# A change to a kernel

A Trainium2 kernel in raw Bass. Each change is traced through the code before it is run; then its result is given, and at the end why.

## The inputs

From the reference program:

~~~python
D_MODEL = 1024
BATCH = 1
SEQ = 128
DEPTH = 2
DEC_BATCH = 1
DEC_SEQ = 256
PAST_LEN = 128
GRID_W = 64
N_MOD = 9
FFN_HIDDEN = 2816
NORM_EPS = 1e-6
GLA_HEADS = 6
GLA_DK = 32
GLA_DV = 64
GLA_QK = GLA_HEADS * GLA_DK
GLA_WIDTH = GLA_HEADS * GLA_DV
GLA_RANK = 16
GLA_TAU = 16.0
GLA_CHUNK = 64
GLA_COLS = 2 * GLA_QK + 2 * GLA_WIDTH + 2 * GLA_RANK
HY_WIDTH = 256
HY_BANDS = 16
HY_EMB = 1 + 2 * HY_BANDS
HY_HIDDEN = 64
HY_CONV_W = 3
HY_TARGET = 1e-2
HY_FAST = 0.3
HY_SLOW = 1.5
HY_COLS = 3 * HY_WIDTH
RW_HEADS = 6
RW_N = 64
RW_WIDTH = RW_HEADS * RW_N
RW_DECAY_RANK = 32
RW_AAA_RANK = 32
RW_GATE_RANK = 64
RW_LN_EPS = 64e-5
RW_COLS = 3 * RW_WIDTH + 2 * RW_DECAY_RANK + RW_AAA_RANK + RW_GATE_RANK
MIX_WIDTH = GLA_WIDTH + HY_WIDTH + RW_WIDTH
IN_COLS = GLA_COLS + HY_COLS + RW_COLS
kernel_name = 'hymba_gla_hyena_rwkv7_flow_backbone_step'
~~~

The reference program's inputs, by name, type and shape:

~~~text
x_prompt: float32 [1, 128, 1024]
x_sample: float32 [1, 256, 1024]
state_gla: float32 [1, 2, 2, 6, 32, 64]
state_rwkv: float32 [1, 2, 2, 6, 64, 64]
c: float32 [1, 1024]
c_ctx: float32 [1024]
ada_w: float32 [2, 1024, 9216]
ada_b: float32 [2, 9216]
ffn1_norm: float32 [2, 1024]
ffn1_w_in: float32 [2, 1024, 5632]
ffn1_w_out: float32 [2, 2816, 1024]
mix_norm: float32 [2, 1024]
mix_w_in: float32 [2, 1024, 3264]
mix_w_out: float32 [2, 1024, 1024]
gla_alpha_w2: float32 [2, 2, 16, 192]
gla_alpha_b: float32 [2, 2, 192]
gla_norm: float32 [2, 64]
hy_conv_w: float32 [2, 3, 768]
hy_conv_b: float32 [2, 768]
hy_w1: float32 [2, 33, 64]
hy_b1: float32 [2, 64]
hy_w2: float32 [2, 64, 64]
hy_b2: float32 [2, 64]
hy_freq: float32 [2, 2, 64]
hy_w3: float32 [2, 64, 512]
hy_bias: float32 [2, 256]
rw_mu: float32 [2, 1312]
rw_w0: float32 [2, 2, 384]
rw_w2: float32 [2, 2, 32, 384]
rw_a0: float32 [2, 384]
rw_a2: float32 [2, 32, 384]
rw_g2: float32 [2, 64, 384]
rw_k_k: float32 [2, 384]
rw_k_a: float32 [2, 384]
rw_r_k: float32 [2, 6, 64]
rw_ln_w: float32 [2, 384]
rw_ln_b: float32 [2, 384]
ffn2_norm: float32 [2, 1024]
ffn2_w_in: float32 [2, 1024, 5632]
ffn2_w_out: float32 [2, 2816, 1024]
final_norm: float32 [1024]
~~~

## The kernel

This version passes the check below. Parts that the changes do not touch are left out, as marked.

~~~python
import math
from contextlib import ExitStack
import numpy as np
import concourse.bass as bass
from concourse import mybir
D_MODEL, DEPTH, N_MOD, FFN = 1024, 2, 9, 2816
CTX, LAT, GRID_W = 128, 256, 64
TOK = CTX + LAT
KT = D_MODEL // 128
C = 64
NCH = TOK // C
PADT = TOK + 4
GLA_H, GLA_DK, GLA_DV, GLA_RANK, GLA_TAU = 6, 32, 64, 16, 16.0
# ... lines 14 to 16 left out
RW_H, RW_N = 6, 64
# ... lines 18 to 21 left out
NORM_EPS, RW_LN_EPS = 1e-6, 64e-5
# ... lines 23 to 61 left out
class Steps:
    def __init__(self, names):
        self.names = names.split()
        self.at = 0
        assert len(set(self.names)) == len(self.names)
    def __getitem__(self, name):
        return self.names.index(name) + 1
    def step(self, name):
        assert self.names[self.at] == name, (self.names[self.at], name)
        self.at += 1
        return 1
def build(nc, x_in, cond, ada_w, ada_b, w1_in, w1_out, mix_in, mix_out, w2_in, w2_out, gains, final_gain, chan, lowrank_a,
# ... lines 74 to 77 left out
    stack = ExitStack()
    names = [0]
    def sb(scope, name, shape, dt=F32):
        names[0] += 1
        return scope.enter_context(nc.sbuf_tensor(f"{name}_{names[0]}", shape, dt))
# ... lines 83 to 85 left out
    with stack:
        X = sb(stack, "x", [128, KT, TOK])
        CST = sb(stack, "const", [128, NCONST])
        MOD = sb(stack, "mod", [128, 3, 3, KT, 2])
        ADB = sb(stack, "ada_bias", [128, DEPTH * N_MOD * KT])
        SCN = sb(stack, "cond_silu", [128, KT, 32])
        EPS = sb(stack, "eps", [128, 2])
        AFF = sb(stack, "norm_scale", [128, 3, KT, 2])
        GATE = sb(stack, "gate", [128, 3, KT, 2])
        GAIN = sb(stack, "gain", [128, 3, KT])
        CHN = sb(stack, "chan", [128, NCHAN])
        DRV = sb(stack, "derived", [128, 25])
        LRA = sb(stack, "lowrank_a", [128, GLA_QK + RW_W])
        LRW = sb(stack, "lowrank_w", [128, RW_W])
        PS = stack.enter_context(nc.psum_tensor("ps", [128, 8 * 512], F32))
        N_SEMS = 39
        SETS = [[stack.enter_context(nc.semaphore(f"{name}{i}")) for i in range(N_SEMS)] for name in "st"]
        SEMS = list(SETS[0])
        SIX = sb(stack, "six_heads", [128, 96])
        WARM = sb(stack, "root_warm", [128, 4])
        numbers = [[sem.num for sem in one] for one in SETS]
        SET_RANGES = [range(min(one), max(one) + 1) for one in numbers]
        assert all(len(one) == N_SEMS for one in SET_RANGES)
        def cst(name, lo=0, hi=None, p0=0, p1=128):
            a, b = CONST[name]
            return CST[p0:p1, a + lo:(b if hi is None else a + hi)]
        def bank(b, n=512, p0=0, p1=128):
            return PS[p0:p1, b * 512:b * 512 + n]
# ... lines 114 to 130 left out
        NEXT = [stack.enter_context(nc.semaphore(f"next{i}")) for i in range(2)]
        GAINS = stack.enter_context(nc.semaphore("gains"))
# ... lines 133 to 273 left out
        class Inverse:
            def __init__(self, scope, sems):
                self.std_done, self.inverse_done, self.spread_done, self.kept = sems
                self.STD = sb(scope, "std", [128, 128])
# ... lines 278 to 281 left out
            def inverse(self, dve):
                nc.vector.memset(self.ALL[:, TOK:WIDE], 1.0)
                dve.wait_ge(self.std_done, 1)
                nc.vector.reciprocal(self.RSTD[ROOTS, :], self.STD[ROOTS, :]).then_inc(self.inverse_done, 1)
# ... lines 286 to 383 left out
        def first_stage(following, buffers):
            load_done, cond_done, x_done, sq_done, acc_done, silu_done, pad_done, mod_done = SEMS[0:8]
            with ExitStack() as scope, nc.Block() as block:
# ... lines 387 to 437 left out
                @block.vector
                def _(dve):
                    nc.vector.memset(SCN[:, :, :], 0.0).then_inc(pad_done, 1)
                    nc.vector.memset(SIX[:, :], 0.0).then_inc(pad_done, 1)
                    nc.vector.memset(EPS[:, 0:1], NORM_EPS)
                    nc.vector.memset(EPS[:, 1:2], RW_LN_EPS).then_inc(pad_done, 1)
                    dve.wait_ge(sq_done, 1)
                    nc.vector.tensor_copy(ACC[:, :], SQ[:, 0, :]).then_inc(acc_done, 1)
                    for dt in range(1, KT - 1):
                        dve.wait_ge(sq_done, dt + 1)
                        dve.wait_ge(acc_done, dt)
                        nc.vector.tensor_tensor(ACC[:, :], ACC[:, :], SQ[:, dt, :], ALU.add).then_inc(acc_done, 1)
# ... lines 450 to 457 left out
                    scale(0).then_inc(mod_done, 1)
# ... lines 459 to 470 left out
        def scale(i):
# ... lines 472 to 478 left out
        def derived_parameters(dve, done):
# ... lines 480 to 482 left out
            nc.vector.tensor_scalar(DRV[:, 22:25], CHN[:, CH["k_a"]:CH["k_a"] + 3], -1.0, 1.0, ALU.mult, ALU.add).then_inc(done, 1)
# ... lines 484 to 494 left out
        ROOTS = slice(0, 96)
# ... lines 496 to 531 left out
        def ffn_stage(lay, which, w_in, w_out, w_mixo, buffers, following=(), ada_sets=0, MO=None):
# ... lines 533 to 543 left out
            with ExitStack() as scope, nc.Block() as block:
# ... lines 545 to 554 left out
                SIL = sb(scope, "silu", [128, 2, TOK])
# ... lines 556 to 615 left out
                def _(act):
# ... lines 617 to 658 left out
                    def out_quad(k, last):
# ... lines 660 to 666 left out
                        for j in range(4):
# ... lines 668 to 683 left out
                            if ends and last and j == 1:
                                act.wait_ge(gain_done, 16)
                                for dt in range(2):
                                    nc.scalar.activation(SIL[:, dt, :], X[:, dt, :], ACT.Identity, scale=FG[:, dt:dt + 1]).then_inc(head_scaled, 1)
# ... lines 688 to 697 left out
                def add_squares(dve, tiles):
                    for dt in tiles:
                        dve.wait_ge(sq_done, dt + 1)
                        if dt:
                            if dt > 1:
                                dve.wait_ge(acc_done, dt - 1)
                            nc.vector.tensor_tensor(NACC[:, :], MO[:, 0, :] if dt == 1 else NACC[:, :], MO[:, dt, :], ALU.add).then_inc(acc_done, 1)
                @block.vector
                def _(dve):
                    W.count_ready(dve, W.rest_ready, 2)
                    if which == 0 and not ada_sets:
                        scale(1).then_inc(derive_done, 1)
                        gate(0).then_inc(derive_done, 1)
                    if g1:
                        scale(2).then_inc(derive_done, 1)
# ... lines 713 to 736 left out
                    if g1:
# ... lines 738 to 741 left out
                        if O:
                            dve.wait_ge(GAINS, 16 * lay + 32)
                            scale(0).then_inc(derive_done, 1)
                    R.inverse(dve)
                    def in_pair(k, last):
# ... lines 747 to 775 left out
                        if ada_sets and last:
                            ADA.add_bias(dve, TURNED_MIX, ADA_NORM, ADA_TO, 1, mod_done)
                            dve.wait_ge(mod_done, 3)
                            scale(1).then_inc(mod_done, 1)
# ... lines 780 to 800 left out
                    def add_next(k, slot):
# ... lines 802 to 804 left out
                        else:
                            dve.wait_ge(nsum_done, k)
                            nc.vector.tensor_tensor(NACC[:, :], NACC[:, :], NSQ[:, slot, :], ALU.add).then_inc(nsum_done, 1)
                    in_pairs(dve, in_pair)
                    peeled(dve, N_OUT // 4, out_quad)
                    if ends:
                        dve.wait_ge(root_done, 1)
                        nc.vector.reciprocal(R.RSTD[ROOTS, :], R.STD[ROOTS, :]).then_inc(final_done, 1)
# ... lines 813 to 917 left out
        def mix_in_stage(lay, P, PR, TG, AL, MO, buffers, following, hyena_at, A):
# ... lines 919 to 921 left out
            AC = Steps("sin1 sin2 spec_h0 spec_h1 zt")
            DV = Steps("a1 n1 m1 r1 s1 t1 clip1 c0 d0 e0 c1 c2 d1 d2 e1 e2 a2 n2 m2 r2 s2 t2 clip2 c3 c4 d3 d4 e3 e4 c5 d5 e5 z w0 w1 filt "
# ... lines 924 to 927 left out
            with ExitStack() as scope, nc.Block() as block:
# ... lines 929 to 966 left out
                def _(act):
# ... lines 968 to 984 left out
                    for n, u in enumerate(UNITS):
                        if n == 6:
                            act.wait_ge(hpe_done, PE["spec_h"])
                            for s in range(2):
                                for q in range(2):
                                    last = nc.scalar.activation(HS[:, 2 * s + q, :], bank(4 + 2 * s + q), ACT.Copy)
                                last.then_inc(hact_done, AC.step(f"spec_h{s}"))
                        if n == 7:
                            act.wait_ge(hpe_done, PE["zt"])
                            nc.scalar.activation(ZT[:, :, :], PS[:, 2048:2048 + 3 * HY_W].rearrange("p (t c) -> p t c", c=HY_W), ACT.Copy)\
                                .then_inc(hact_done, AC.step("zt"))
# ... lines 996 to 1005 left out
                        if n in (1, 3):
                            i = (n + 1) // 2
                            act.wait_ge(hdve_done, DV[f"clip{i}"])
                            nc.scalar.activation(H[i - 1], H[i - 1], ACT.Sin).then_inc(hact_done, AC.step(f"sin{i}"))
# ... lines 1010 to 1015 left out
                def _(dve):
                    def wait_own(name):
                        dve.wait_ge(hdve_done, DV[name])
                    def tap(i, name, at):
# ... lines 1020 to 1024 left out
                        op.then_inc(hdve_done, DV.step(f"{name}{i}"))
# ... lines 1026 to 1034 left out
                    def turns(i):
# ... lines 1036 to 1042 left out
                        nc.vector.tensor_scalar(u, bank(3 + i, TOK, 0, HY_HID), chn("hy_b", i - 1, 0, HY_HID),
                                                chn("hy_f", i - 1, 0, HY_HID), ALU.add, ALU.mult).then_inc(hdve_done, DV.step(f"a{i}"))
                        wait_own(f"a{i}")
                        nc.vector.tensor_scalar(RN, u, 1.0 / TWO_PI, magic, ALU.mult, ALU.add)\
                            .then_inc(hdve_done, DV.step(f"n{i}"))
                        wait_own(f"n{i}")
                        nc.vector.tensor_scalar(RN, RN, magic, None, ALU.subtract).then_inc(hdve_done, DV.step(f"m{i}"))
                        for part, name in ((p1, "r"), (p2, "s"), (p3, "t")):
                            dve.wait_ge(hdve_done, DV[f"{name}{i}"] - 1)
                            nc.vector.scalar_tensor_tensor(u, RN, -part, u, ALU.mult, ALU.add)\
                                .then_inc(hdve_done, DV.step(f"{name}{i}"))
                        wait_own(f"t{i}")
                        nc.vector.tensor_scalar(u, u, 3.1415925, -3.1415925, ALU.min, ALU.max).then_inc(hdve_done, DV.step(f"clip{i}"))
                    def taps():
# ... lines 1057 to 1060 left out
                        nc.vector.tensor_tensor(WH[:, :, 0, :], src[:, :, 0, :], win, ALU.mult).then_inc(hdve_done, DV.step("w0"))
                        nc.vector.tensor_tensor(WH[:, :, 1, :], src[:, :, 1, :], winb, ALU.mult).then_inc(hdve_done, DV.step("w1"))
                        wait_own("w1")
                        nc.vector.tensor_tensor(EO[:, :, 0, :], WH[:, :, 0, :], WH[:, :, 1, :], ALU.add)
                        nc.vector.tensor_tensor(EO[:, :, 1, :], WH[:, :, 1, :], WH[:, :, 0, :], ALU.subtract).then_inc(hdve_done, DV.step("filt"))
                    def spectrum(s):
                        dve.wait_ge(hact_done, AC[f"spec_h{s}"])
# ... lines 1068 to 1071 left out
                        for i, (z, h) in enumerate(((zc, he), (zs, ho), (zs, he), (zc, ho))):
                            nc.vector.tensor_tensor(PRD[:, i, :], z, h, ALU.mult).then_inc(hdve_done, DV.step("p" + "abcd"[i] + str(s)))
                        wait_own(f"pd{s}")
                        nc.vector.tensor_tensor(YS[:, 2 * s, :], PRD[:, 0, :], PRD[:, 1, :], ALU.add)
                        nc.vector.tensor_tensor(YS[:, 2 * s + 1, :], PRD[:, 2, :], PRD[:, 3, :], ALU.subtract).then_inc(hdve_done, DV.step(f"y{s}"))
                    def hyena_out():
# ... lines 1078 to 1081 left out
                        last.then_inc(hdve_done, DV.step("yb"))
# ... lines 1083 to 1086 left out
                        last.then_inc(hdve_done, DV.step("out"))
# ... lines 1088 to 1120 left out
                    for n in range(N_MIX):
# ... lines 1122 to 1130 left out
                        if n == 4:
                            wait_own("e5")
                            nc.vector.tensor_tensor(Z[:, :, :], UC[:, 0:2, :], UC[:, 2:4, :], ALU.mult).then_inc(hdve_done, DV.step("z"))
# ... lines 1134 to 1155 left out
                def _(pe):
                    def filter_layer(i):
# ... lines 1158 to 1160 left out
                        if i == 2:
                            pe.wait_ge(hact_done, AC["sin1"])
                            mm(bank(5, TOK, 0, HY_HID), HW[0:64, 64:128], H[0]).then_inc(hpe_done, PE.step("h2"))
                        if i == 3:
                            pe.wait_ge(hact_done, AC["sin2"])
# ... lines 1166 to 1168 left out
                    def filter_spectrum():
                        pe.wait_ge(hdve_done, DV["filt"])
# ... lines 1171 to 1178 left out
                    def signal_to_tokens():
                        pe.wait_ge(hdve_done, DV["z"])
                        pe.wait_ge(hact_done, AC["spec_h1"])
# ... lines 1182 to 1186 left out
                    def signal_spectrum(s):
                        pe.wait_ge(hact_done, AC["zt"])
# ... lines 1189 to 1196 left out
                    def signal_back():
                        pe.wait_ge(hdve_done, DV["y1"])
# ... lines 1199 to 1247 left out
        class Pair:
            EARLY = ("loww0 loww low kk kspread".split(), "kx2 sig0 sigw siga kt e1 e2 kstd".split(), "cum km rk kfloor kinv kk bn".split())
            def __init__(self, place, sems, lay, pr, banks, shared, PR, TG, AL, MO, shared_free=None):
                self.load_done, self.pe_done, self.act_done, self.dve_done, self.pool_done = sems
                self.lay, self.pr, self.TG, self.AL, self.shared_free = lay, pr, TG, AL, shared_free
                self.b0, self.b1, self.b2, self.b3 = *banks, shared
                self.r, self.k, self.v = (PR[:, pr + 3 * i, 0:TOK] for i in range(3))
                z2 = range(2)
                self.made = ((), (), ())
                self.bg = self.b0
                self.PE = Steps("loww0 loww low kk kspread g vt bonus nat0 nat1 gram00 gram01 gram02 gram10 gram11 gram12 " +
                                " ".join(f"s{i}_{z}" for i in ("1", "2") for z in z2) + " s2q_0 s2q_1 s3_0 s3q_0 s3_1 s3q_1 " +
# ... lines 1260 to 1270 stand in the diff
                self.SIG = place("sig_w", [128, 2, TOK])
                self.CUM = place("cum", [128, 2, TOK])
# ... lines 1273 to 1278 left out
                self.BT = place("bk_tok", [128, 2, NCH, 2, RW_N])
                self.UV = place("uv", [128, 2, NCH, 2, RW_N])
                self.ST = place("state_t", [128, 2, 4, RW_N])
                self.DEC = place("chunk_decay", [128, 4, 4])
                self.NRM = self.E3[ROOTS, 1, 0:128]
# ... lines 1284 to 1298 left out
            def pair_banks(self, z):
                return (self.b2, self.b3) if z else (self.b0, self.b1)
# ... lines 1301 to 1304 left out
            def gram_banks(self, z, b):
                first = (3 * z + b) * 2 % 3
                second = (first + 1) % 3
                both = PS[:, self.b0 * 512:self.b0 * 512 + 1536].rearrange("p (b x) -> p b x", x=512)
# ... lines 1309 to 1311 left out
            def act_step(self, last, name):
                last.then_inc(self.act_done, self.AC.step(name))
            def dve_step(self, last, name):
# ... lines 1315 to 1320 stand in the diff
            def begin_early(self):
                self.late = self.part(True)
                self.PE, self.AC, self.DV = self.part(False)
            def begin_late(self, sems):
# ... lines 1325 to 1327 left out
                self.late[2] = Steps(" ".join(["st_init", "ab0", "ab1", "r", "bon", "bl"] + names[names.index("d0"):]))
                self.PE, self.AC, self.DV = self.late
            def in_banks(self, b0, b1, b2, bank_of_gate):
                self.b0, self.b1, self.b2, self.bg = b0, b1, b2, bank_of_gate
            def after_pe(self, eng, name):
                if name not in self.made[0]:
                    eng.wait_ge(self.pe_done, self.PE[name])
            def after_act(self, eng, name):
                if name not in self.made[1]:
                    eng.wait_ge(self.act_done, self.AC[name])
            def after_dve(self, eng, name):
                if name not in self.made[2]:
                    eng.wait_ge(self.dve_done, self.DV[name])
            def after_pool(self, eng, name):
                eng.wait_ge(self.pool_done, self.PL[name])
# ... lines 1343 to 1354 left out
            def pe_key_rank(self, pe):
                at = self.pr * 128
                if self.b2 == self.b0:
                    self.after_act(pe, "sigw")
                self.pe_step(mm(bank(self.b2, TOK), LRA[0:32, GLA_QK + at:GLA_QK + at + 128], self.AL[:, :]), "low")
            def pe_gate(self, pe):
                at = self.pr * 128
                self.after_act(pe, "sigw")
                self.pe_step(mm(bank(self.bg, TOK), LRW[64:128, at:at + 128], self.TG[64:128, :]), "g")
            def pe_norm(self, pe):
                self.after_act(pe, "siga" if self.b1 == self.b2 else "sigw")
                self.pe_step(head_sums(self.b1, self.KX2), "kk")
            def pe_turn_v(self, pe):
                self.after_act(pe, "siga")
                for c, e in PROBS:
                    last = mm(bank(self.b2, TOK)[half(1 - e), c * C:c * C + C], self.v[:, c * C:c * C + C],
# ... lines 1371 to 1377 stand in the diff
                self.after_dve(pe, "rk")
                self.pe_step(mm(bank(self.bg, TOK), cst("heads"), self.RK), "bonus")
            def pe_nat(self, pe, z):
                if z == 0:
                    self.after_act(pe, "first")
                    self.after_dve(pe, "ab0")
                    b_nat, b_turned = self.b0, self.b1
                else:
                    self.after_act(pe, "vt")
                    self.after_dve(pe, "ab1")
                    b_nat, b_turned = self.b2, self.b0
# ... lines 1389 to 1510 left out
            def pe_mean(self, pe):
                self.after_act(pe, "o")
                self.pe_step(mm(bank(self.b0, TOK), cst("heads"), self.O), "mu")
            def pe_var(self, pe):
# ... lines 1515 to 1521 stand in the diff
                    nc.gpsimd.tensor_copy(self.AR[:, z, :, 2, :], cst("istack").unsqueeze(1).to_broadcast([128, NCH // 2, C]))
                self.pool_step(nc.gpsimd.memset(self.UV[:, :, :, :, :].rearrange("p z c e v -> p (z c e v)"), 0.0), "identity")
            def pool_decay(self, pool):
                self.after_act(pool, "e1")
                starts = self.E1[:, 1, 0:TOK:C]
                ends = self.E1[:, 0, C - 1:TOK:C]
                nc.gpsimd.tensor_copy(self.DEC[:, 0:2, 0], ends[:, 0:2])
# ... lines 1529 to 1534 stand in the diff
                                                       cst("istack").unsqueeze(1).to_broadcast([128, NCH, C]), ALU.add), f"q{z}")
            def act_square(self, act):
                self.act_step(nc.scalar.activation(self.KX2, self.k, ACT.Square, scale=self.chn("k_k")), "kx2")
            def act_decay_rates(self, act, z):
                self.after_pe(act, ("loww0", "loww")[z])
                self.act_step(nc.scalar.activation(self.SIG[:, z, :], bank((self.b0, self.b1)[z], TOK), ACT.Sigmoid, bias=self.chn("w0", 3 * z)),
                              ("sig0", "sigw")[z])
            def act_key_rate(self, act):
                self.after_pe(act, "low")
                self.act_step(nc.scalar.activation(self.AA, bank(self.b2, TOK), ACT.Sigmoid, bias=self.chn("a0")), "siga")
            def act_key_factor(self, act):
                self.after_act(act, "siga")
                at = 22 + self.pr
                self.act_step(nc.scalar.activation(self.KM, self.AA, ACT.Identity, scale=self.chn("k_a"), bias=DRV[:, at:at + 1]), "kt")
            def act_gate(self, act):
                self.after_pe(act, "g")
                self.act_step(nc.scalar.activation(self.G2, bank(self.bg, TOK), ACT.Copy), "g")
            def act_key_root(self, act):
                self.after_dve(act, "kfloor")
                self.act_step(nc.scalar.activation(self.NRM, self.NRM, ACT.Sqrt), "kstd")
# ... lines 1555 to 1575 left out
            def act_inverse(self, act, i, z):
# ... lines 1577 to 1579 left out
                self.act_step(nc.scalar.activation(dst[:, z, :, :], bank(bb if i == 6 else ba, TOK).rearrange("p (c t) -> p c t", t=C), ACT.Copy),
                              f"s{i}_{z}")
            def put_u(self, copy, t, e):
                for z in range(2):
                    cs = [c for zz, s, c in chunks(t) if zz == z]
                    n = len(cs)
                    src = bank(self.b2)[half(e), (2 * z + 2 - n) * 64:(2 * z + 2) * 64].rearrange("p (n v) -> p n v", v=RW_N)
                    last = copy(self.UV[half(e), z, cs[0]:cs[-1] + 1:max(cs[-1] - cs[0], 1), e, :], src)
                return last
            def act_u(self, act, t):
                self.after_pe(act, f"u{t}")
                self.act_step(self.put_u(nc.scalar.copy, t, 1), f"u{t}")
            def act_o(self, act):
                load_root_table(1 + self.pr)
                self.after_pe(act, "o3")
                self.act_step(nc.scalar.activation(self.O, bank(self.b1, TOK), ACT.Copy), "o")
# ... lines 1596 to 1604 stand in the diff
                self.dve_step(nc.vector.memset(self.ST[:, 0, 0:4:2, :], 0.0), "st_init")
            def dve_key_floor(self, dve):
                self.after_pe(dve, "kk")
                self.dve_step(nc.vector.tensor_scalar(self.NRM, bank(self.b1, 128, 0, 96), 1e-24, None, ALU.max), "kfloor")
            def dve_keys(self, dve):
                self.after_act(dve, "kt")
                self.tt(self.KM, self.k, self.KM, ALU.mult, "km")
                self.after_dve(dve, "km")
                self.dve_step(nc.vector.scalar_tensor_tensor(self.RK, self.r, self.chn("r_k"), self.KM, ALU.mult, ALU.mult), "rk")
            def dve_decay_sums(self, dve):
                self.after_act(dve, "sigw")
                nc.vector.tensor_tensor_scan(self.CUM[:, 0, :], cst("scan", 0, TOK), self.SIG[:, 0, :], 0.0, ALU.mult, ALU.add)
                self.dve_step(nc.vector.tensor_tensor_scan(self.CUM[:, 1, ::-1], cst("scan", TOK, 2 * TOK)[:, ::-1], self.SIG[:, 1, ::-1], 0.0,
                                                           ALU.mult, ALU.add), "cum")
            def dve_key_inverse(self, dve):
                self.after_act(dve, "kstd")
                self.dve_step(nc.vector.reciprocal(self.NRM, self.NRM), "kinv")
# ... lines 1622 to 1698 left out
            def dve_state(self, dve, t):
# ... lines 1700 to 1704 left out
                else:
                    self.after_dve(dve, f"st{t - 1}")
                src = bank(self.b0)[:, 256:512].rearrange("p (m v) -> p m v", v=64)[:, ms, :]
                self.tt(self.TMP[:, ms, :], src, self.ST[:, t % 2, ms, :], ALU.add, f"sum{t}")
                self.after_dve(dve, f"sum{t}")
                if t:
                    self.after_pe(dve, f"o{t - 1}")
                self.tt(self.ST[:, (t + 1) % 2, ms, :], self.TMP[:, ms, :], self.DEC[:, t, ms].unsqueeze(2).to_broadcast([128, n, RW_N]),
                        ALU.mult, f"st{t}")
            def dve_centre(self, dve):
                self.after_pe(dve, "mu")
                self.dve_step(nc.vector.scalar_tensor_tensor(self.OC, bank(self.b0, TOK), -1.0 / RW_N, self.O, ALU.mult, ALU.add), "oc")
# ... lines 1717 to 1724 stand in the diff
                self.tt(self.ON, self.OG, bank(self.b2, TOK), ALU.mult, "on")
                self.after_dve(dve, "on")
                nc.vector.tensor_tensor(self.OTU[:, 0:CTX], self.ON[:, 0:CTX], self.BON[:, 0:CTX], ALU.add)
                grid = "p (c r) -> p c r"
                self.tt(self.OTU[:, CTX:TOK].rearrange("p (r c) -> p c r", c=GRID_W), self.ON[:, CTX:TOK].rearrange(grid, c=GRID_W),
                        self.BON[:, CTX:TOK].rearrange(grid, c=GRID_W), ALU.add, "out")
        class Gla:
            def __init__(self, place, sems, lay, banks, P, MO):
                self.load_done, self.pe_done, self.act_done, self.dve_done, self.pool_done = sems
# ... lines 1734 to 1743 stand in the diff
                self.EP = place("exp_cum", [128, 4, W386])
                self.EN = place("exp_minus_cum", [128, 4, W386])
                self.SS = place("chunk_start_state", [128, 2, 2, NCH, GLA_DV])
                self.SN = place("std", [128, 128])
# ... lines 1748 to 1762 left out
            HALF = ((0, 128, 0, 4), (1, 64, 4, 6))
# ... lines 1764 to 1773 left out
            def act_step(self, last, name):
                last.then_inc(self.act_done, self.AC.step(name))
            def dve_step(self, last, name):
                last.then_inc(self.dve_done, self.DV.step(name))
            def pool_step(self, last, name):
                last.then_inc(self.pool_done, self.PL.step(name))
            def after_pe(self, eng, name):
                eng.wait_ge(self.pe_done, self.PE[name])
            def after_act(self, eng, name):
                eng.wait_ge(self.act_done, self.AC[name])
            def after_dve(self, eng, name):
                eng.wait_ge(self.dve_done, self.DV[name])
            def after_pool(self, eng, name):
                eng.wait_ge(self.pool_done, self.PL[name])
# ... lines 1788 to 1861 left out
            def pe_between(self, pe):
                self.after_dve(pe, "s2")
                for heads in ((0, 1, 2, 3), (4, 5)):
                    for z in range(2):
                        for c in range(NCH):
                            for h in heads:
                                r, t = 32 * (h % 4), h // 4
                                out = bank(self.b0 + h // 2, TOK)[half(h % 2), c * C:c * C + C]
# ... lines 1870 to 1872 left out
            def pe_norm(self, pe):
                self.after_dve(pe, "og")
                for i in range(3):
                    for j in range(3):
# ... lines 1877 to 1889 stand in the diff
                nc.scalar.activation(out[:, 0:2, :], in_[:, 0:2, :], func, **kw)
                self.act_step(nc.scalar.activation(out[0:64, 2:4, :], in_[0:64, 2:4, :], func, **kw), name)
            def act_abs_exp(self, act):
                self.after_dve(act, "xb1")
                self.both(self.EX, self.XB, ACT.Abs, "abs")
                self.after_act(act, "abs")
                self.both(self.EX, self.EX, ACT.Exp, "exp", scale=-1.0)
            def act_log(self, act):
                self.after_act(act, "exp")
                self.both(self.EX, self.EX, ACT.Ln, "ln", bias=1.0)
            def act_exp_cum(self, act):
                self.after_dve(act, "scan")
                self.both(self.EP, self.CU, ACT.Exp, "ep", scale=1.0 / GLA_TAU)
            def act_exp_minus_cum(self, act):
                self.both(self.EN, self.CU, ACT.Exp, "en", scale=-1.0 / GLA_TAU)
            def act_v(self, act):
                self.after_pe(act, "vt")
                self.act_step(nc.scalar.activation(self.VT, self.sums(), ACT.Copy), "vt")
            def act_k(self, act):
                self.after_pe(act, "kt1")
                self.act_step(nc.scalar.activation(self.KTK[:, :, :, :].rearrange("p z t c -> p (z t) c"),
                                                   PS[:, self.b0 * 512:self.b0 * 512 + 6 * 256].rearrange("p (n c) -> p n c", c=256)[:, :, 0:GLA_QK],
                                                   ACT.Copy), "kt")
            def act_update(self, act):
                self.after_pe(act, "upd")
                self.after_dve(act, "kd")
                self.act_step(nc.scalar.activation(self.U, PS[:, self.b0 * 512:self.b0 * 512 + 1536], ACT.Copy), "upd")
# ... lines 1917 to 1925 stand in the diff
                self.after_pe(dve, f"decay{part}")
                for b, t, z, n in (((self.b0, 0, 0, 128), (self.b1, 0, 1, 128), (self.b2, 1, 0, 64)), ((self.b0, 1, 1, 64),))[part]:
                    last = nc.vector.tensor_scalar(self.XB[0:n, 2 * t + z, :], bank(b, W386, 0, n), chn("alpha_b", 2 * t + z, 0, n), None, ALU.add)
                self.dve_step(last, f"xb{part}")
            def dve_log_decay(self, dve):
                self.after_act(dve, "ln")
                for t, n, _, _ in self.HALF:
                    last = nc.vector.scalar_tensor_tensor(self.XB[0:n, 2 * t:2 * t + 2, :], self.XB[0:n, 2 * t:2 * t + 2, :], 0.0,
                                                          self.EX[0:n, 2 * t:2 * t + 2, :], ALU.min, ALU.subtract)
                self.dve_step(last, "la")
            def dve_decay_sums(self, dve, t):
                n = (128, 64)[t]
                self.after_dve(dve, "la")
                nc.vector.tensor_tensor_scan(self.CU[0:n, 2 * t, :], cst("scan_pad", 0, W386, 0, n), self.XB[0:n, 2 * t, :], 0.0, ALU.mult, ALU.add)
# ... lines 1940 to 1959 left out
            def dve_states(self, dve, i):
# ... lines 1961 to 1979 left out
                self.dve_step(last, f"s{i}")
            def dve_scores(self, dve, i):
                z, heads = i % 2, range(i // 2 * 3, i // 2 * 3 + 3)
                self.after_pe(dve, f"att{i}")
                if i == 3:
                    self.after_dve(dve, "s2")
                for h in heads:
                    last = nc.vector.tensor_tensor(self.AM[i][:, h % 3, :, :], bank(self.b0 + h % 3, TOK).rearrange("p (n i) -> p n i", i=128),
                                                   cst("gla_causal", z * 128, z * 128 + 128).unsqueeze(1).to_broadcast([128, 3, 128]), ALU.mult)
                self.dve_step(last, f"att{i}")
            def dve_gated(self, dve):
                self.after_act(dve, "sq")
                for a, b, at in self.SIDES:
                    last = nc.vector.scalar_tensor_tensor(self.SG[:, :, at:at + b - a], self.SG[:, :, at:at + b - a], chn("gla_norm"),
# ... lines 1994 to 2001 stand in the diff
                    self.after_dve(dve, "og")
                for a, b, at in self.SIDES:
                    last = nc.vector.tensor_tensor(self.OT[:, i, a:b], bank(self.b0 + i)[:, a:b], self.SG[:, i, at:at + b - a], ALU.mult)
                self.dve_step(last, f"out{i}")
        def mixers_stage(lay, homes, A, P, PR, TG, AL, MO, sets, ada_first, ada_to, following):
            with nc.Block() as block:
                LEFT, RIGHT = Place(homes.above), Place(homes.right_at)
                G = Gla(Place(0, decay_in=LEFT, exp=LEFT, exp_cum=LEFT, exp_minus_cum=LEFT, cum=LEFT, std=LEFT, chunk_start_state=RIGHT, score=RIGHT, k_tok=RIGHT),
# ... lines 2010 to 2020 left out
                assert B_ROWS.at <= homes.hyena_rows and B_LEFT.at <= row_at
# ... lines 2022 to 2027 stand in the diff
                def keep_busy(pe, b, n):
                    for _ in range(n):
                        mm(bank(b, 128), cst("ident"), cst("ident"))
                def after_shared(pe):
                    A.after_act(pe, "g")
# ... lines 2033 to 2047 left out
                def after_gla(eng):
                    eng.wait_ge(G.dve_done, G.DV["out2"])
                def after_first_inverse(eng):
                    after_gla(eng)
                    eng.wait_ge(A.dve_done, A.DV["s9_1"])
                def after_first_pair(eng):
                    eng.wait_ge(A.dve_done, A.DV["out"])
# ... lines 2055 to 2533 left out
                def _(pool):
                    A.pool_init(pool)
                    G.pool_init(pool)
# ... lines 2537 to 2545 stand in the diff
                    C.pool_init(pool)
# ... lines 2547 to 2552 stand in the diff
                        G.act_silu(act)
# ... lines 2554 to 2576 left out
                        A.act_inverse(act, 5, 0)
                        G.act_square(act)
# ... lines 2579 to 2585 stand in the diff
                        B.act_decay_rates(act, 1)
                        C.in_banks(6, 6, 6, 6)
                        after_first_inverse(act)
                        C.act_square(act)
                        B.act_key_rate(act)
# ... lines 2591 to 2597 stand in the diff
                        B.act_gate(act)
                        B.act_v(act)
# ... lines 2600 to 2602 left out
                        C.act_key_rate(act)
                        C.act_key_factor(act)
# ... lines 2605 to 2616 stand in the diff
                        after_first_pair(act)
                        C.in_banks(0, 1, 2, 0)
# ... lines 2619 to 2655 left out
                        B.act_u(act, 3)
                        C.act_u(act, 3)
# ... lines 2658 to 2667 stand in the diff
                        A.act_v(act)
                        A.act_first_keys(act)
# ... lines 2670 to 2689 left out
                        A.act_inverse(act, 5, 0)
                        A.act_inverse(act, 5, 1)
# ... lines 2692 to 2698 stand in the diff
                        B.act_decay_rates(act, 1)
                        B.act_key_rate(act)
# ... lines 2701 to 2707 stand in the diff
                        A.act_u(act, 1)
                        C.act_decay_rates(act, 0)
# ... lines 2710 to 2716 left out
                        A.act_u(act, 2)
                        C.act_decays(act)
# ... lines 2719 to 2728 stand in the diff
                        after_first_pair(act)
                        C.in_banks(0, 1, 2, 0)
# ... lines 2731 to 2767 left out
                        B.act_o(act)
                        C.act_u(act, 3)
# ... lines 2770 to 2778 stand in the diff
                        A.dve_init(dve)
                        G.dve_low_keys(dve)
# ... lines 2781 to 2828 left out
                        A.dve_x(dve, 0)
                        B.dve_keys(dve)
# ... lines 2831 to 2837 stand in the diff
                        B.dve_init(dve)
                        B.dve_bonus(dve)
# ... lines 2840 to 2853 left out
                        ada_bias(dve, 1)
                        C.dve_keys(dve)
# ... lines 2856 to 2862 stand in the diff
                        B.dve_gram(dve, 0, 2)
                        A.dve_dev_inverse(dve)
# ... lines 2865 to 2943 left out
                    else:
# ... lines 2945 to 2996 left out
                        B.dve_keys(dve)
# ... lines 2998 to 3004 stand in the diff
                        B.dve_rates(dve)
# ... lines 3006 to 3021 left out
                        A.dve_u(dve, 3)
# ... lines 3023 to 3029 stand in the diff
                        B.dve_gram(dve, 1, 0)
# ... lines 3031 to 3151 left out
    before = (t[:, None] < t[None, :], t[:, None] > t[None, :])
# ... lines 3153 to 3202 left out
    A = lambda a: np.asarray(a)
# ... lines 3204 to 3294 left out
~~~

## The check

Each version is built for the chip and then run in the instruction-level simulator with its race detector on. The run must end, and the outputs must be finite and agree with the reference within bounds. A version can fail by a data race, a semaphore race, a deadlock, NaN or inf, wrong values, a read of memory that it has not written, or a refusal by the build. The simulator fills memory that was never written with NaN and refuses most reads of bytes that still belong to an earlier tile.

## Change 1, to the kernel above

~~~diff
--- before.py
+++ after.py
@@ -1260,11 +1260,12 @@
                                 " ".join(f"s{i}_{z}" for i in ("4", "5", "6", "7", "8", "9") for z in z2) + " " +
                                 " ".join(f"x{t} u{t} s{t} o{t}" for t in range(3)) + " x3 u3 o3 mu var vspread")
                 self.AC = Steps("kx2 sig0 sigw siga kt e1 e2 kstd g vt first bt00 bt01 bt02 bt10 bt11 bt12 " +
-                                " ".join(f"s{i}_{z}" for i in (1, 2, 3, 5, 6) for z in z2) + " u0 u1 u2 u3 o sq std")
+                                " ".join(f"s{i}_{z}" for i in (1, 2, 3, 5, 6) for z in z2) + " u0 u1 u2 u3 o sq")
                 self.DV = Steps("cum km rk kfloor kinv kk bn st_init bon bl ab0 ab1 r d0 et0 d1 et1 mr00 mr01 mr02 mr10 mr11 mr12 " +
                                 " ".join(f"s{i}_{z}" for i in ("1", "2q", "3q", "4", "7", "8", "9") for z in z2) + " " +
-                                " ".join(f"x{t} u{t} sum{t} st{t}" for t in range(3)) + " x3 u3 oc og vinv on out")
-                self.PL = Steps("identity decay q0 q1")
+                                " ".join(f"x{t} u{t} sum{t} st{t}" for t in range(3)) + " x3 u3 oc og vst on out")
+                self.PL = Steps("identity decay q0 q1 vinv")
+                self.pooled = False
                 self.XQ = place("power_and_q", [128, 2, NCH, 2, C])
                 flat = self.XQ[:, :, :, :, :].rearrange("p z c x t -> p (z c x t)")
                 self.KX2, self.KK, self.AA, self.KM = (flat[:, i * TOK:i * TOK + TOK] for i in range(4))
@@ -1315,6 +1316,11 @@
                 last.then_inc(self.dve_done, self.DV.step(name))
             def pool_step(self, last, name):
                 last.then_inc(self.pool_done, self.PL.step(name))
+            def key_root_on_pool(self, key_first):
+                self.pooled = True
+                self.PL = Steps("kinv identity decay q0 q1 vinv" if key_first else "identity decay kinv q0 q1 vinv")
+                self.AC = Steps(" ".join(n for n in self.AC.names if n != "kstd"))
+                self.DV = Steps(" ".join(n for n in self.DV.names if n != "kinv"))
             def part(self, late):
                 names = [[n for n in steps.names if (n in early) != late] for steps, early in zip((self.PE, self.AC, self.DV), self.EARLY)]
                 return [Steps(" ".join(n)) for n in names]
@@ -1371,7 +1377,10 @@
                               cst("ident", 64 * e, 64 * e + 64))
                 self.pe_step(last, "vt")
             def pe_spread_k(self, pe):
-                self.after_dve(pe, "kinv")
+                if self.pooled:
+                    self.after_pool(pe, "kinv")
+                else:
+                    self.after_dve(pe, "kinv")
                 self.pe_step(spread_heads(self.b1, self.NRM), "kspread")
             def pe_bonus(self, pe):
                 self.after_act(pe, "g")
@@ -1515,7 +1524,7 @@
                 self.after_act(pe, "sq")
                 self.pe_step(head_sums(self.b2, self.SQ), "var")
             def pe_spread_v(self, pe):
-                self.after_dve(pe, "vinv")
+                self.after_pool(pe, "vinv")
                 self.pe_step(spread_heads(self.b2, self.NRV), "vspread")
             def pool_init(self, pool):
                 for z in range(2):
@@ -1529,6 +1538,12 @@
                 nc.gpsimd.tensor_copy(self.DEC[:, 0:4, 1], ends[:, 2:6])
                 nc.gpsimd.tensor_copy(self.DEC[:, 0:2, 2], starts[:, 1::-1])
                 self.pool_step(nc.gpsimd.tensor_copy(self.DEC[:, 0:4, 3], starts[:, 5:1:-1]), "decay")
+            def pool_key_root(self, pool):
+                self.after_dve(pool, "kfloor")
+                self.pool_step(nc.gpsimd.tensor_scalar(self.NRM, self.NRM, -0.5, None, ALU.pow), "kinv")
+            def pool_root(self, pool):
+                self.after_dve(pool, "vst")
+                self.pool_step(nc.gpsimd.tensor_scalar(self.NRV, self.NRV, -0.5, None, ALU.pow), "vinv")
             def pool_q(self, pool, z):
                 self.after_dve(pool, f"et{z}")
                 self.pool_step(nc.gpsimd.tensor_tensor(self.XQ[:, z, :, 1, :], self.XQ[:, z, :, 0, :],
@@ -1596,9 +1611,6 @@
             def act_deviation(self, act):
                 self.after_dve(act, "oc")
                 self.act_step(nc.scalar.activation(self.SQ, self.OC, ACT.Square), "sq")
-            def act_root(self, act):
-                self.after_pe(act, "var")
-                self.act_step(nc.scalar.activation(self.NRV, bank(self.b2, 128, 0, 96), ACT.Sqrt, scale=1.0 / RW_N, bias=EPS[ROOTS, 1:2]), "std")
             def tt(self, out, x, y, op, name):
                 self.dve_step(nc.vector.tensor_tensor(out, x, y, op), name)
             def dve_init(self, dve):
@@ -1717,8 +1729,8 @@
                 self.after_dve(dve, "oc")
                 self.dve_step(nc.vector.scalar_tensor_tensor(self.OG, self.OC, self.chn("ln_w"), self.G2, ALU.mult, ALU.mult), "og")
             def dve_dev_inverse(self, dve):
-                self.after_act(dve, "std")
-                self.dve_step(nc.vector.reciprocal(self.NRV, self.NRV), "vinv")
+                self.after_pe(dve, "var")
+                self.dve_step(nc.vector.tensor_scalar(self.NRV, bank(self.b2, 128, 0, 96), 1.0 / RW_N, RW_LN_EPS, ALU.mult, ALU.add), "vst")
             def dve_out(self, dve):
                 self.after_pe(dve, "vspread")
                 self.after_dve(dve, "og")
@@ -1734,10 +1746,10 @@
                 self.lay, self.P = lay, P
                 self.b0, self.b1, self.b2 = banks
                 self.PE = Steps("decay0 decay1 vt kt0 kt1 even upd att0 att1 att2 att3 inter norm spread0 spread1 spread2")
-                self.AC = Steps("silu abs exp ln vt ep en kt upd sq std")
+                self.AC = Steps("silu abs exp ln vt ep en kt upd sq")
                 self.DV = Steps("k1 xb0 xb1 la scan qs qd kd " + " ".join(f"u{i} s{i}" for i in range(3)) +
-                                " att0 att1 att2 att3 og rn out0 out1 out2")
-                self.PL = Steps("zero")
+                                " att0 att1 att2 att3 og nst out0 out1 out2")
+                self.PL = Steps("zero rn")
                 self.XB = place("decay_in", [128, 4, W386])
                 self.EX = place("exp", [128, 4, W386])
                 self.CU = place("cum", [128, 4, W386])
@@ -1877,13 +1889,16 @@
                         last = mm(bank(self.b0, 128, 32 * j, 32 * j + 32), SIX[:, 32 * i:32 * i + 32], self.SQ[:, i, 128 * j:128 * j + 128], i == 0, i == 2)
                 self.pe_step(last, "norm")
             def pe_spread(self, pe):
-                self.after_dve(pe, "rn")
+                self.after_pool(pe, "rn")
                 for i in range(3):
                     self.pe_step(spread_heads(self.b0 + i, self.SN[ROOTS, :], 2 * i), f"spread{i}")
             def pool_init(self, pool):
                 for z, c in ((0, 0), (1, 1)):
                     last = nc.gpsimd.memset(self.SS[:, :, z, c, :], 0.0)
                 self.pool_step(last, "zero")
+            def pool_root(self, pool):
+                self.after_dve(pool, "nst")
+                self.pool_step(nc.gpsimd.tensor_scalar(self.SN[ROOTS, :], self.SN[ROOTS, :], -0.5, None, ALU.pow), "rn")
             def act_silu(self, act):
                 self.act_step(nc.scalar.activation(self.SG, self.SG, ACT.Silu), "silu")
             def both(self, out, in_, func, name, **kw):
@@ -1917,9 +1932,6 @@
             def act_square(self, act):
                 self.after_pe(act, "inter")
                 self.act_step(nc.scalar.activation(self.SQ, self.sums(), ACT.Square), "sq")
-            def act_root(self, act):
-                self.after_pe(act, "norm")
-                self.act_step(nc.scalar.activation(self.SN[ROOTS, :], bank(self.b0, 128, 0, 96), ACT.Sqrt, scale=1.0 / GLA_DV, bias=EPS[ROOTS, 0:1]), "std")
             def dve_low_keys(self, dve):
                 self.dve_step(nc.vector.tensor_copy(self.K1, self.P[64:128, T_QK1, 1:1 + W386]), "k1")
             def dve_decay_in(self, dve, part):
@@ -1994,8 +2006,8 @@
                                                           self.sums()[:, :, a:b], ALU.mult, ALU.mult)
                 self.dve_step(last, "og")
             def dve_inverse(self, dve):
-                self.after_act(dve, "std")
-                self.dve_step(nc.vector.reciprocal(self.SN[ROOTS, :], self.SN[ROOTS, :]), "rn")
+                self.after_pe(dve, "norm")
+                self.dve_step(nc.vector.tensor_scalar(self.SN[ROOTS, :], bank(self.b0, 128, 0, 96), 1.0 / GLA_DV, NORM_EPS, ALU.mult, ALU.add), "nst")
             def dve_out(self, dve, i):
                 self.after_pe(dve, f"spread{i}")
                 if i == 0:
@@ -2022,6 +2034,8 @@
                 C_SUMS, C_BONUS = Place(B_RIGHT.at), Place(homes.above - 4 * TOK)
                 C = Pair(homes.outer(cum=C_SUMS, bonus=C_BONUS), SEMS[20:25], lay, 2, (6, 6, 6), 6, PR, TG, AL, MO)
                 assert C_SUMS.at <= late_at and C_BONUS.at <= homes.above and homes.hyena_rows + 4 * 6 * TOK <= homes.above - 4 * TOK
+                B.key_root_on_pool(False)
+                C.key_root_on_pool(True)
                 B.shared_free, C.shared_free = (C.dve_done, C.DV["kk"]), (B.act_done, B.AC["s6_1"])
                 ADA = Ada(None, SEMS[10:15], 2, [7] * sets, 1, None, mod_row)
                 bias_done = SEMS[25]
@@ -2537,9 +2551,13 @@
                     A.pool_decay(pool)
                     A.pool_q(pool, 0)
                     A.pool_q(pool, 1)
+                    G.pool_root(pool)
                     after_gla(pool)
                     B.pool_init(pool)
                     B.pool_decay(pool)
+                    B.pool_key_root(pool)
+                    C.pool_key_root(pool)
+                    A.pool_root(pool)
                     B.pool_q(pool, 0)
                     B.pool_q(pool, 1)
                     after_first_pair(pool)
@@ -2547,6 +2565,8 @@
                     C.pool_decay(pool)
                     C.pool_q(pool, 0)
                     C.pool_q(pool, 1)
+                    B.pool_root(pool)
+                    C.pool_root(pool)
                 @block.scalar
                 def _(act):
                     if sets == 4:
@@ -2579,7 +2599,6 @@
                         A.act_inverse(act, 5, 1)
                         A.act_inverse(act, 6, 0)
                         A.act_inverse(act, 6, 1)
-                        G.act_root(act)
                         after_gla(act)
                         B.act_square(act)
                         B.act_decay_rates(act, 0)
@@ -2591,7 +2610,6 @@
                         B.act_key_factor(act)
                         B.act_decays(act)
                         A.act_u(act, 0)
-                        B.act_key_root(act)
                         C.act_decay_rates(act, 0)
                         ada_row(act, 1)
                         act.wait_ge(G.load_done, 64)
@@ -2605,12 +2623,10 @@
                         A.act_u(act, 2)
                         C.act_decays(act)
                         A.act_u(act, 3)
-                        C.act_key_root(act)
                         B.act_keys_out(act, 0, 0)
                         A.act_o(act)
                         B.act_keys_out(act, 0, 1)
                         A.act_deviation(act)
-                        A.act_root(act)
                         B.act_keys_out(act, 0, 2)
                         B.act_keys_out(act, 1, 0)
                         B.act_keys_out(act, 1, 1)
@@ -2658,10 +2674,8 @@
                         B.act_o(act)
                         C.act_o(act)
                         B.act_deviation(act)
-                        B.act_root(act)
                         C.act_deviation(act)
                         ada_row(act, 3)
-                        C.act_root(act)
                     else:
                         G.act_silu(act)
                         A.act_gate(act)
@@ -2692,7 +2706,6 @@
                         G.act_square(act)
                         A.act_inverse(act, 6, 0)
                         A.act_inverse(act, 6, 1)
-                        G.act_root(act)
                         after_gla(act)
                         B.act_square(act)
                         B.act_decay_rates(act, 0)
@@ -2701,7 +2714,6 @@
                         B.act_key_factor(act)
                         A.act_u(act, 0)
                         B.act_decays(act)
-                        B.act_key_root(act)
                         C.in_banks(6, 6, 6, 6)
                         after_first_inverse(act)
                         C.act_square(act)
@@ -2719,10 +2731,8 @@
                         A.act_u(act, 3)
                         B.act_keys_out(act, 0, 0)
                         A.act_o(act)
-                        C.act_key_root(act)
                         B.act_keys_out(act, 0, 1)
                         A.act_deviation(act)
-                        A.act_root(act)
                         B.act_keys_out(act, 0, 2)
                         B.act_keys_out(act, 1, 0)
                         B.act_keys_out(act, 1, 1)
@@ -2770,9 +2780,7 @@
                         C.act_o(act)
                         B.act_deviation(act)
                         ada_row(act, 1)
-                        B.act_root(act)
                         C.act_deviation(act)
-                        C.act_root(act)
                 @block.vector
                 def _(dve):
                     if sets == 4:
@@ -2831,7 +2839,6 @@
                         A.dve_u(dve, 0)
                         B.dve_key_floor(dve)
                         A.dve_state(dve, 0)
-                        B.dve_key_inverse(dve)
                         A.dve_x(dve, 1)
                         B.dve_unit_keys(dve)
                         B.dve_rates(dve)
@@ -2856,7 +2863,6 @@
                         C.dve_key_floor(dve)
                         B.dve_gram(dve, 0, 0)
                         A.dve_u(dve, 3)
-                        C.dve_key_inverse(dve)
                         B.dve_gram(dve, 0, 1)
                         A.dve_centre(dve)
                         C.dve_unit_keys(dve)
@@ -2998,7 +3004,6 @@
                         B.dve_key_floor(dve)
                         A.dve_state(dve, 0)
                         A.dve_x(dve, 1)
-                        B.dve_key_inverse(dve)
                         A.dve_u(dve, 1)
                         B.dve_unit_keys(dve)
                         A.dve_state(dve, 1)
@@ -3023,7 +3028,6 @@
                         C.dve_key_floor(dve)
                         B.dve_gram(dve, 0, 1)
                         A.dve_centre(dve)
-                        C.dve_key_inverse(dve)
                         B.dve_gram(dve, 0, 2)
                         A.dve_dev_inverse(dve)
                         C.dve_unit_keys(dve)
~~~

### Trace

1. Hunks in order.
   - Pair step lists: AC loses `std`, DV turns `vinv` into `vst`, PL gains `vinv`, and `pooled` is new.
   - `key_root_on_pool` rebuilds PL, AC and DV.
   - `pe_spread_k` waits on Pool if pooled, and `pe_spread_v` waits on Pool.
   - New `pool_key_root` (NRM) and `pool_root` (NRV). Pair `act_root` is gone.
   - `dve_dev_inverse` reads PSUM bank b2 into NRV.
   - Gla gets the same treatment: `nst` on DVE from bank b0, `rn` on Pool, buffer SN.
   - B gets `key_root_on_pool(False)` and C gets `(True)`, before `shared_free`.
   - The Pool queue gains six calls. The ACT and DVE queues lose the root and key-inverse calls in both branches.

2. Step assertions on Pool, by hand.
   - A: `pool_init` identity=1, decay=2, q0=3, q1=4, then `A.pool_root` vinv=5. The list is `identity decay q0 q1 vinv`.
   - G: zero=1, rn=2.
   - B: init 1, decay 2, `pool_key_root` kinv 3, q0 4, q1 5, root 6. This matches `"identity decay kinv q0 q1 vinv"`.
   - C: key root 1, then after the first pair identity 2, decay 3, q0 4, q1 5, vinv 6. This matches the key-first list.

3. ACT and DVE counts.
   - B ACT, four-set branch: square, rates 0 and 1, siga, kt, decays (e1, e2), then gate and v. The list without `kstd` reads `kx2 sig0 sigw siga kt e1 e2 g vt`, so they agree. C has the same shape.
   - In the other branch `B.act_key_root` follows the decays and is removed; C's is removed after `A.act_o`.
   - B and C DV become `cum km rk kfloor kk bn ...`, and the DVE queue runs keys, floor, unit keys. Agrees.
   - `vst` and `nst` sit where `vinv` and `rn` sat, and the calls keep their names and places.

4. Does A lose a step it still needs? A is never pooled. Its `kstd` and `kinv` stay in AC and DV, and `EARLY` still names both, so `part` splits A as before. `begin_late` takes DV names from `d0` on, which now carries `vst`. `pe_spread_k` for A takes the `else` arm. Closed.

5. Stale numbers? `B.shared_free, C.shared_free = (C.dve_done, C.DV["kk"]), (B.act_done, B.AC["s6_1"])` is evaluated after both `key_root_on_pool` calls. With `kinv` gone, C's kk is the fifth DVE step: cum, km, rk, kfloor, kk. The captured wait is 5, which is the true count. Had the order been reversed, the captured wait would have been 6. Closed by the placement of the two new lines.

6. Legality of the Pool operations. `nc.gpsimd.tensor_scalar(self.NRM, self.NRM, -0.5, None, ALU.pow)` has SBUF in and out. NRM is `self.E3[ROOTS, 1, 0:128]`, and SN comes from `place`. NRV's definition is left out, but it is fed to `spread_heads`, and TensorE reads only SBUF. GpSimd therefore never touches PSUM, as the Trainium skill's PSUM page demands. The form with `None` and one op is already used on DVE for `magic`. Whether `pow` is accepted on GpSimd is something the Trainium skill does not say; this stays a residual risk.

7. Legality of the DVE operations. `tensor_scalar(self.NRV, bank(self.b2, 128, 0, 96), 1.0 / RW_N, RW_LN_EPS, ALU.mult, ALU.add)` has one PSUM input, fp32, with immediates. G uses bank b0 with 1/64 and 1e-6.

8. Values. Old: 1/sqrt(v/64 + eps). New: (v/64 + eps)^-0.5. EPS column 1 is RW_LN_EPS and column 0 is NORM_EPS, so the constants match. NRM is floored at 1e-24, giving at most 1e12, finite. Rows of SN with a zero sum give 1e-6^-0.5 = 1000, as before. The norm matmuls write all 32 rows of each block `32*j`, so no unwritten row among those previously read is newly read.

9. Is NRM ordered across engines? kfloor (DVE) is followed by `after_dve(pool, "kfloor")`, the Pool write, `after_pool(pe, "kinv")`, and the TensorE read. The completion semaphore rides on each producer. The same chain holds for NRV through vst and vinv, and for SN through nst and rn. The next writer of E3 is left out, but it already had to follow TensorE's kspread read, which now follows Pool. No printed line leaves it open.

10. Banks. TensorE writes `var` in b2, DVE reads after `var`, and vspread writes b2 only after vinv, hence after vst. For G, `norm` writes b0, nst reads it, and spread0 writes b0 after rn. The old ACT reader is gone, so its access no longer needs ordering against them. C's banks change at trace time through `in_banks`. The DVE calls are left out, yet `dve_centre` and `dve_out` on that queue already use `self.b0` and `self.b2` around this call.

11. Deadlock through the longer Pool queue, G first. `G.pool_root` stands behind `A.pool_q(pool, 1)`, which needs A's et1. The old `G.act_root` stood behind `A.act_inverse(act, 6, 1)`, which is later in A's chain than et1. Nothing new is demanded.

12. B key root. It stands behind `after_gla`, B identity and `B.pool_decay`, which waits for e1. The old `act_key_root` stood behind `B.act_decays` on ACT, which produces e1, and behind `after_gla(act)`. kfloor precedes `B.dve_unit_keys` on DVE. No cycle.

13. C key root and `A.pool_root` stand before `B.pool_q`. Could C kfloor or A vst need B's q?
    - DV order puts s1_0 after mr12, and q feeds the power steps whose DVE names start there.
    - On DVE, `C.dve_key_floor` stands before `B.dve_gram(dve, 0, 1)`, and `A.dve_dev_inverse` comes right after `B.dve_gram(dve, 0, 2)` in the second branch and around `B.dve_gram(dve, 0, 2)` in the first. Both precede mr12.
    - Could TensorE reach a q consumer before A's `var`? The `s2q` product also needs B's s1 copies from DVE, which follow A's old vinv. The old order would already have locked, so `var` comes earlier on TensorE. No cycle.
    - Nor does late q harm its bytes: readers wait by name on Pool.

14. First pair and the end. `after_first_pair(pool)` waits for A's `out`, which needs vinv. `A.pool_root` is issued before that wait, so it closes. At the end `B.pool_root` stands behind C's q1. B's deviation on ACT already follows `C.act_o`, which depends on C's whole chain, so B's vst is later than C's q1 anyway. `C.pool_root` waits on C's vst. After B's vinv, both can proceed.

15. Semaphore races. Each pool_done is raised by Pool only, and each dve_done by DVE only. C's kinv is value 1 and identity value 2 on the same queue, and waits use the rebuilt list. No second engine can meet a wait.

16. Waits lost with the removed ACT calls: kfloor, var and norm on ACT. Following ACT work such as `B.act_gate` and `B.act_keys_out` has its own waits, and `act_first_keys` is left out. `after_gla(act)` directly follows the removed G root and is stronger than it.

17. Weighing. Every named step lines up in both branches, and every inserted Pool wait is implied by an older dependency. The riskiest new access is Pool's in-place write of NRM between DVE and TensorE, closed by `self.after_pool(pe, "kinv")`. What remains is the acceptance of `pow` on GpSimd and a left-out line that leaned on ACT's kfloor wait. The forecast is a pass.

Verdict before the run: it passes the check (chance of passing: 82 in 100).

### Result

The version was refused by the build.

~~~text
AssertionError: tensor_scalar on nc.gpsimd: op0=pow and op1=bypass must each be one of bypass, add, subtract, mult, max, min, is_equal, is_gt, is_ge, is_le, is_lt, the Pool engine's TENSOR_SCALAR op set (neuron-cc: NCC_IXCG966 "Instruction engine check failed (Pool)"; a bit-vector op pair is a Vector-engine-only form there, NCC_IBIR766). not_equal and the bit-vector ops run on nc.vector.tensor_scalar; divide, pow, mod and abs_max on neither engine's tensor_scalar
  line 3140, in build: mixers_stage(lay, homes, A, P, PR, TG, AL, MO, ADA_SETS[lay], ada_first, ADA_TO[lay],
  line 2547, in mixers_stage: @block.gpsimd
  line 2554, in _: G.pool_root(pool)
  line 1901, in pool_root: self.pool_step(nc.gpsimd.tensor_scalar(self.SN[ROOTS, :], self.SN[ROOTS, :], -0.5, None, ALU.pow), "rn")
~~~

## Trying a fix

The message refuses `pow` as op0 of `nc.gpsimd.tensor_scalar`, and says that neither engine's `tensor_scalar` takes it. Step 6 left this open. The build stops at `G.pool_root`, line 1901, the first of the pool root calls that it reaches; the change wrote the same form in `pool_key_root` and in Pair's `pool_root`, so all three must change. The one-op form on DVE for `magic` uses `subtract`, which proves nothing for `pow`. A repair needs x to the power -0.5 on Pool in another instruction. `tensor_tensor` takes the exponent as data, so a column of -0.5 must exist in SBUF. `EPS` gains one, set on DVE: every pool root already waits for a later DVE step.

~~~diff
--- before.py
+++ after.py
@@ -90,5 +90,5 @@
         ADB = sb(stack, "ada_bias", [128, DEPTH * N_MOD * KT])
         SCN = sb(stack, "cond_silu", [128, KT, 32])
-        EPS = sb(stack, "eps", [128, 2])
+        EPS = sb(stack, "eps", [128, 3])
         AFF = sb(stack, "norm_scale", [128, 3, KT, 2])
         GATE = sb(stack, "gate", [128, 3, KT, 2])
@@ -441,4 +441,5 @@
                     nc.vector.memset(SIX[:, :], 0.0).then_inc(pad_done, 1)
                     nc.vector.memset(EPS[:, 0:1], NORM_EPS)
+                    nc.vector.memset(EPS[:, 2:3], -0.5)
                     nc.vector.memset(EPS[:, 1:2], RW_LN_EPS).then_inc(pad_done, 1)
                     dve.wait_ge(sq_done, 1)
@@ -1541,8 +1542,8 @@
             def pool_key_root(self, pool):
                 self.after_dve(pool, "kfloor")
-                self.pool_step(nc.gpsimd.tensor_scalar(self.NRM, self.NRM, -0.5, None, ALU.pow), "kinv")
+                self.pool_step(nc.gpsimd.tensor_tensor(self.NRM, self.NRM, EPS[ROOTS, 2:3].to_broadcast([96, 128]), ALU.pow), "kinv")
             def pool_root(self, pool):
                 self.after_dve(pool, "vst")
-                self.pool_step(nc.gpsimd.tensor_scalar(self.NRV, self.NRV, -0.5, None, ALU.pow), "vinv")
+                self.pool_step(nc.gpsimd.tensor_tensor(self.NRV, self.NRV, EPS[ROOTS, 2:3].to_broadcast([96, 128]), ALU.pow), "vinv")
             def pool_q(self, pool, z):
                 self.after_dve(pool, f"et{z}")
@@ -1899,5 +1900,5 @@
             def pool_root(self, pool):
                 self.after_dve(pool, "nst")
-                self.pool_step(nc.gpsimd.tensor_scalar(self.SN[ROOTS, :], self.SN[ROOTS, :], -0.5, None, ALU.pow), "rn")
+                self.pool_step(nc.gpsimd.tensor_tensor(self.SN[ROOTS, :], self.SN[ROOTS, :], EPS[ROOTS, 2:3].to_broadcast([96, 128]), ALU.pow), "rn")
             def act_silu(self, act):
                 self.act_step(nc.scalar.activation(self.SG, self.SG, ACT.Silu), "silu")
~~~

No pool root uses `tensor_scalar` any more, and no step count changes. The exponent is set long before `kfloor`, `vst` or `nst` on the same DVE queue, so Pool's existing waits cover it. `EPS` grows by 4 bytes per partition, a small risk to the space total. The larger risk is that Pool's `tensor_tensor` refuses `pow` too, since the message speaks only of `tensor_scalar`. A wait lost with the removed ACT calls may still show behind it. Chance of passing: 66 in 100.

The patched version passed the check.

The run confirms that the build takes `pow` in a `tensor_tensor` on Pool with a broadcast exponent, and that the results meet the check; the patched version was not run on a chip. The patch cures the fault, adds no wait and gives up no part of the change. All three roots were mended together, so no run tested one alone. The space that the third `EPS` column takes raised no objection.

## Why change 1 failed

The rule that decides the case comes from the message: an ALU op is accepted per engine and per instruction form, and neither engine's `tensor_scalar` computes a power. Before the change no printed line asked for one: the roots were ScalarE `ACT.Sqrt` activations, and the inverses were `nc.vector.reciprocal`.

On a chip. The build refuses this version, so no program exists and nothing reaches a chip.

The trace in hindsight. Step 6 saw the open question, whether `pow` is accepted on GpSimd, but did not settle it. Step 17 then kept it as a residual beside a chance of 82, and its forecast of a pass was wrong. Its sentence that every inserted Pool wait is implied by an older dependency is also too broad. B's q0 and q1 now stand behind `A.pool_root`, which waits for A's `vst`. In B's step list `et0` and `et1` come before the `mr` steps, and `A.dve_dev_inverse` follows `B.dve_gram(dve, 0, 2)` on DVE, so the old waits of B's q did not include that step.

The printed code gave no precedent for the new form. Every `tensor_scalar` shown in the passing kernel is on `nc.vector`, with ops such as `mult`, `add`, `subtract`, `min` and `max`. No `pow` appears there on any engine, and the three new Pool calls all rest on it.

Step 13 closes late q with "readers wait by name on Pool", which no printed line shows for q. Its conclusion agrees with the run of the patched version, which keeps the same Pool order. Step 16 likewise says that `B.act_keys_out` has its own waits, but its body is left out; of the two calls that it names, only the wait of `act_gate` is printed. The left-out line that step 17 feared, one leaning on ACT's kfloor wait, did not show in that run either.

Steps 2 and 5 hold on recount, including `kk` as C's fifth DVE step.

To carry over. When a change moves arithmetic to another engine, or gives an instruction an ALU op that it did not have before, check each pair of instruction form and ALU op against that engine's accepted set. By the message `tensor_scalar` takes `pow` neither on `nc.gpsimd` nor on `nc.vector`, while the build accepted the `tensor_tensor` form on `nc.gpsimd` with a broadcast exponent.
